# A change to a kernel

A Trainium2 kernel in Tile for eight cores. Each change is traced through the code before it is run; then its result is given, and at the end why.

## The inputs

From the reference program:

~~~python
D_MODEL = 1024
BATCH = 1
SEQ = 1024
DEPTH = 2
N_META = 16
HEAD_DIM = 64
A_Q_HEADS = D_MODEL // HEAD_DIM
A_KV_HEADS = A_Q_HEADS // 4
IDX_HEADS = 8
IDX_DIM = 64
B_HEADS = D_MODEL // HEAD_DIM
D_FF = 4 * D_MODEL
BLOCK = 128
TOPK_MAX = 256
ROPE_THETA = 10000.0
EPS = 1e-6
N_A = DEPTH // 2
N_B = DEPTH - N_A
A_Q_W = A_Q_HEADS * HEAD_DIM
A_KV_W = A_KV_HEADS * HEAD_DIM
IDX_Q_W = IDX_HEADS * IDX_DIM
A_SPLITS = (A_Q_W, A_Q_W + A_KV_W, A_Q_W + 2 * A_KV_W,
            A_Q_W + 2 * A_KV_W + IDX_Q_W, A_Q_W + 2 * A_KV_W + IDX_Q_W + IDX_DIM)
A_IN_W = A_SPLITS[-1] + IDX_HEADS
B_W = B_HEADS * HEAD_DIM
KV_IN_W = 2 * B_W + B_HEADS
kernel_name = "yoco_dsa_fox_hybrid"
_drawn_inputs = setup_float32
def setup_float32(seed: int = 0) -> dict:
    key = jax.random.key(0)
    ks = jax.random.split(key, 18)
    def dense(k, shape, fan_in, scale=1.0):
        return jax.random.normal(k, shape, jnp.float32) * (scale * fan_in ** -0.5)
    def gain(k, shape):
        return 1.0 + 0.02 * jax.random.normal(k, shape, jnp.float32)
    kv_kv = dense(ks[11], (D_MODEL, 2 * B_W), D_MODEL)
    kv_f = dense(ks[17], (D_MODEL, B_HEADS), D_MODEL, 0.25)
    return {
        "x": jax.random.normal(ks[0], (BATCH, SEQ, D_MODEL), jnp.float32),
        "meta_tokens": jax.random.normal(ks[1], (N_META, D_MODEL), jnp.float32),
        "attn_norm": gain(ks[2], (DEPTH, D_MODEL)),
        "mlp_norm": gain(ks[3], (DEPTH, D_MODEL)),
        "mlp_w1": dense(ks[4], (DEPTH, D_MODEL, D_FF), D_MODEL),
        "mlp_w2": dense(ks[5], (DEPTH, D_FF, D_MODEL), D_FF),
        "a_w_in": dense(ks[6], (N_A, D_MODEL, A_IN_W), D_MODEL),
        "a_q_gain": gain(ks[7], (N_A, HEAD_DIM)),
        "a_k_gain": gain(ks[8], (N_A, HEAD_DIM)),
        "a_w_out": dense(ks[9], (N_A, A_Q_W, D_MODEL), A_Q_W),
        "kv_norm": gain(ks[10], (D_MODEL,)),
        "kv_w": jnp.concatenate([kv_kv, kv_f], axis=1),
        "kv_f_bias": jax.random.uniform(ks[12], (B_HEADS,), jnp.float32, 1.0, 4.0),
        "kv_k_gain": gain(ks[13], (HEAD_DIM,)),
        "b_w_q": dense(ks[14], (N_B, D_MODEL, B_W), D_MODEL),
        "b_q_gain": gain(ks[15], (N_B, HEAD_DIM)),
        "b_w_out": dense(ks[16], (N_B, B_W, D_MODEL), B_W),
    }
def setup_float32(seed=0):
    import zlib
    import numpy as np
    out = dict(_drawn_inputs(seed))
    spreads = {}
    factors = {'attn_norm': 3.578,
     'a_q_gain': 8.0,
     'a_k_gain': 8.0,
     'kv_norm': 8.0,
     'kv_k_gain': 8.0,
     'b_q_gain': 8.0}
    for name, (base, spread) in spreads.items():
        noise = np.random.default_rng([zlib.crc32(name.encode()), seed]).standard_normal(out[name].shape)
        drawn = base * np.exp(spread * noise) if base else spread * noise
        out[name] = __import__('jax').numpy.asarray(drawn.astype(out[name].dtype))
    for name, factor in factors.items():
        out[name] = (out[name] * factor).astype(out[name].dtype)
    return out
def setup_inputs():
    return {k: jnp.asarray(v).astype(jnp.bfloat16) for k, v in setup_float32(0).items()}
~~~

## The kernel

This version passes the check below. Parts that the changes do not touch are left out, as marked.

~~~python
from contextlib import ExitStack
import numpy as np
from concourse import mybir
import concourse.bass as bass
F16 = mybir.dt.float16
BF = mybir.dt.bfloat16
F32 = mybir.dt.float32
ALU = mybir.AluOpType
ACT = mybir.ActivationFunctionType
AX = mybir.AxisListType
G8 = [list(range(8))]
DBG = None
EPS = 1e-6
NEG = -1e9
NIT = 8
def input_shard_spec():
    return {}
def _tables():
# ... lines 19 to 42 left out
    blk = np.kron(np.eye(2), np.ones((64, 64))).astype(np.float32) / 64.0
    maskT = np.where(p[:, None] > p[None, :], NEG, 0.0).astype(np.float32)
    mats = np.stack([perm, blk, maskT, maskT.T], axis=1)
    return cs, rw, np.ascontiguousarray(mats)
def kernel(tc, ins, outs):
    nc = tc.nc
    V, S, PL, PE = nc.vector, nc.scalar, nc.gpsimd, nc.tensor
# ... lines 50 to 53 left out
    eye_d = nc.inline_tensor(np.eye(128, dtype=np.float32))
# ... lines 55 to 60 left out
    with ExitStack() as ctx:
# ... lines 62 to 67 left out
        def wload(dst, src, after=None):
            i = nc.sync.dma_start(out=dst, in_=src)
            if len(wchain) >= 2:
                dep(i, wchain[-2], "pace")
            if after is not None:
                dep(i, after, "gate")
            wchain.append(i)
            return i
# ... lines 76 to 82 left out
        eye = eyet[:]
        nc.scalar.dma_start(out=eye, in_=eye_d[:, :])
# ... lines 85 to 91 left out
        wrows = win[0].rearrange("(c p) n -> p c n", p=128)
        nc.sync.dma_start(out=wkiwi[:], in_=wrows[:, :, 2048:2120])
# ... lines 94 to 98 left out
        for hh in range(2):
            nc.sync.dma_start(out=wIv[:, :, 256 * hh : 256 * hh + 256], in_=wrows[:, :, 1536 + 256 * hh : 1792 + 256 * hh])
        rwt = pp.tile([128, 6], F32, name="rwt")
        nc.gpsimd.dma_start(out=rwt[:], in_=rw_d[bass.ds(pid, 1), :, :])
# ... lines 103 to 108 left out
        wKVv = wKV[:].rearrange("p (c n) -> p c n", c=8)
        nc.sync.dma_start(out=wKVv[:, :, 0:256], in_=wrows[:, :, 1024:1280])
        wQ = [wtile(), wtile()]
# ... lines 112 to 114 left out
        def load_w1(l, b, pool="a", after=None):
            t = wtile(pool)
            v = t[:].rearrange("p (c n) -> p c n", c=8)
            wload(v, ins["mlp_w1"][l].rearrange("(c p) n -> p c n", p=128)[:, :, 512 * b : 512 * b + 512], after)
            return v
        def load_w2(l, b, pool="a", after=None):
            t = wtile(pool)
            v = t[:].rearrange("p (f n) -> p f n", f=4)
            wload(v, ins["mlp_w2"][l].rearrange("(f p) n -> p f n", p=128)[:, 4 * b : 4 * b + 4, :], after)
            return v
        def pin(i):
            return tc.keep_in_program_order(i)
# ... lines 127 to 131 left out
        V.tensor_copy(eyeb[:], eye)
# ... lines 133 to 139 left out
        V.memset(epst[:], EPS)
# ... lines 141 to 143 left out
        eyeeps = pp.tile([128, 128], F32, name="eyeeps")
# ... lines 145 to 149 left out
        iot = pp.tile([128, 1040], F32, name="iot")
        def rsqrt_act(dst, src, n, scale=1.0, bias=None):
            S.activation(dst, src, ACT.Ln, scale=scale, bias=epst[:n, :] if bias is None else bias)
            S.activation(dst, dst, ACT.Exp, scale=-0.5)
        with tc.sbuf_pool(name="L0", bufs=1) as p0:
            oT = p0.tile([128, 8, 130], F16, name="oT")
            kT = p0.tile([128, 4, 1040], F16, name="kT")
            vaug = p0.tile([128, 9, 4, 128], F16, name="vaug")
            qhi = p0.tile([128, 16, 130], F16, name="qhi")
            q2 = p0.tile([68, 16, 130], F16, name="q2")
            B = p0.tile([128, 1040], BF, name="B")
            vmall = p0.tile([16, 256], F16, name="vmall")
            k2 = p0.tile([68, 4, 1040], F16, name="k2")
            with tc.sbuf_pool(name="L0i", bufs=1) as pi, tc.psum_pool(name="psA", bufs=4) as ps:
                kiall = pi.tile([128, 8, 260], F16, name="kiall")
                kall = pi.tile([128, 8, 520], F16, name="kall")
                vall = pi.tile([128, 8, 256], F16, name="vall")
                with tc.collective(replica_groups=G8, shared_outs=[kiall[:], kall[:], vall[:], vmall[:]], sems=4) as cc:
                    wps = ps.tile([128, 512], F32, name="wps", tag="sm")
# ... lines 169 to 172 left out
                    jk = pi.tile([128, 1040], BF, name="jk", tag="jk", bufs=2)
                    S.activation(jk[:, 0:1024], xn[:], ACT.Square, accum_out=s2[:, 0:1])
                    jk2 = pi.tile([128, 1040], BF, name="jk2", tag="jk", bufs=2)
                    V.scalar_tensor_tensor(jk2[0:2, 0:1024], xm[:], 1.0, xm[:], ALU.mult, ALU.mult, accum_out=s2[0:2, 1:2])
                    gps = ps.tile([128, 16], BF, name="gps", tag="sm")
                    PE.transpose(gps[:], growA[:], eyeb[0:16, 0:16])
                    V.tensor_copy(gA[:], gps[:])
                    xps = ps.tile([128, 8, 128], BF, name="xps", tag="sm")
                    for c in range(8):
                        PE.transpose(xps[:, c, :], xn[:, c * 128 : (c + 1) * 128], eyeb[:])
                    xmps = ps.tile([128, 8, 2], BF, name="xmps", tag="sm")
# ... lines 184 to 187 left out
                    S.copy(xT[:, 4:8, 0:128], xps[:, 4:8, :])
                    vr = pi.tile([128, 2, 2], F32, name="vr")
                    nt = pi.tile([128, 2], F32, name="nt")
                    dgv = pi.tile([128, 2, 130], F32, name="dgv")
                    PL.memset(dgv[:, :, 128:130], 0.0)
                    def rstat(w_):
                        a = slice(w_, w_ + 1)
                        V.tensor_scalar(vr[:, 0, a], s2[:, a], 1.0 / 1024.0, EPS, ALU.mult, ALU.add)
                        S.activation(vr[:, 1, a], vr[:, 0, a], ACT.Ln)
                        S.activation(vr[:, 1, a], vr[:, 1, a], ACT.Exp, scale=-0.5)
                        V.tensor_tensor(nt[:, a], vr[:, 1, a], vr[:, 1, a], ALU.mult)
                        V.tensor_tensor(nt[:, a], nt[:, a], vr[:, 0, a], ALU.mult)
                        V.tensor_scalar(nt[:, a], nt[:, a], -0.5, 1.5, ALU.mult, ALU.add)
                        V.tensor_tensor(vr[:, 1, a], vr[:, 1, a], nt[:, a], ALU.mult)
                    rstat(0)
                    xhl = pi.tile([128, 2, 8, 130], BF, name="xhl")
                    for c in range(8):
                        S.activation(xhl[:, 0, c, :], xT[:, c, :], ACT.Copy, scale=gA[:, c : c + 1])
                        V.scalar_tensor_tensor(xhl[:, 1, c, :], xT[:, c, :], gA[:, c : c + 1], xhl[:, 0, c, :], ALU.mult, ALU.subtract)
                        if c == 1:
                            rstat(1)
# ... lines 209 to 214 stand in the diff
                            for hl in range(2):
                                i_ = PE.matmul(dst, lhsT=w[:, c, col0 : col0 + ncol], rhs=xhl[:, hl, c, 0:n], start=c == 0 and hl == 0, stop=c == 7 and hl == 1)
                                if pin_ and first is None:
                                    pin(i_)
                                first = first or i_
                        return first
                    kips = ps.tile([64, 130], F32, name="kips", tag="sm")
                    proj(kips[:], wkiwi, 0, 64, 130)
                    vps = ps.tile([128, 2, 130], F32, name="vps", tag="sm")
                    PE.matmul(vps[:], lhsT=onesf[:], rhs=dgv[:], start=True, stop=True)
                    bc = pi.tile([128, 2, 130], F32, name="bc")
                    V.tensor_copy(bc[:], vps[:])
                    vbc, rbc = bc[:, 0, :], bc[:, 1, :]
                    ki32 = pi.tile([64, 130], F32, name="ki32")
                    V.tensor_tensor(ki32[:], kips[:], rbc[0:64, :], ALU.mult)
                    kirot = ps.tile([64, 130], F32, name="kirot", tag="sm")
                    PE.matmul(kirot[:], lhsT=perm[0:64, 0:64], rhs=ki32[:], start=True, stop=True)
                    kia = pi.tile([64, 130], F32, name="kia")
# ... lines 233 to 235 left out
                    V.tensor_tensor(kia[:], kia[:], kib[:], ALU.add)
                    kicat = pi.tile([128, 2, 130], F16, name="kicat")
                    V.tensor_copy(kicat[0:64, 0, :], kia[:])
                    S.copy(kicat[64:128, 0, :], kia[:])
                    V.tensor_tensor(kicat[0:64, 1, :], kia[:], kicat[0:64, 0, :], ALU.subtract)
                    V.tensor_copy(kicat[64:128, 1, :], kicat[0:64, 1, :])
                    inc = cc.remote_dma_broadcast_einops(kiall[:], kicat[:].rearrange("p a f -> p (a f)"), remote_sem=cc.sems[0], repeat="R p f -> S p R f")
                    cc.wait_inc(cc.sems[0], inc, acquire=[kiall[:]])
                    wips = ps.tile([128, 8], F32, name="wips", tag="sm")
# ... lines 245 to 250 left out
                    S.activation(sg[:], wips[:], ACT.Sign)
                    wis = pi.tile([128, 8], F32, name="wis")
                    S.copy(wis[:], wips[:])
# ... lines 254 to 256 left out
                    for p_ in range(2):
                        qp = ps.tile([128, 2, 128], F32, name="qips", tag="lp")
# ... lines 259 to 261 left out
                        S.copy(t_[:], qp[:])
                        qi32.append(t_)
                    for p_ in range(2):
                        qirot = ps.tile([128, 2, 128], F32, name="qirot", tag="lp")
# ... lines 266 to 270 left out
                        V.tensor_tensor(qia[:], qia[:], qib[:], ALU.add)
                        js = slice(2 * p_, 2 * p_ + 2)
                        S.copy(qih[:, js, :], qia[:])
                        V.tensor_tensor(qil[:, js, :], qia[:], qih[:, js, :], ALU.subtract)
                    class Grp:
                        pass
                    def q_proj(n_, chunks, w, E=None):
                        G = Grp()
                        m_ = len(chunks)
                        G.m, G.a = m_, chunks[0]
                        G.p = ps.tile([128, 3, 130], F32, name="qps", tag="sm")
                        for jj, j in enumerate(chunks):
                            proj(G.p[:, jj, :], w[j // 4], 128 * (j % 4), 128, 130, n_ == "q")
                        G.raw = pi.tile([128, 3, 130], F32, name="raw", tag="raw", bufs=3)
                        G.sqt = pi.tile([128, 3, 130], F32, name="sqt", tag="sqt", bufs=3)
                        return G
                    def q_evac(G, g, tag):
                        m_ = G.m
                        pin(S.activation(G.sqt[:, 0:m_, :], G.p[:, 0:m_, :], ACT.Square))
                        pin(S.activation(G.raw[:, 0:m_, :], G.p[:, 0:m_, :], ACT.Copy, scale=g))
                        G.st = ps.tile([128, 3, 130], F32, name="nst", tag=tag)
                        PE.matmul(G.st[:, 0:m_, :], lhsT=blk, rhs=G.sqt[:, 0:m_, :], start=True, stop=False)
                        PE.matmul(G.st[:, 0:m_, :], lhsT=eyeeps[:], rhs=vbc.unsqueeze(1).to_broadcast([128, m_, 130]), start=False, stop=True)
                    def q_norm(G, tag):
                        m_ = G.m
                        scl = G.sqt
                        pin(S.activation(scl[:, 0:m_, :], G.st[:, 0:m_, :], ACT.Ln))
                        pin(S.activation(scl[:, 0:m_, :], scl[:, 0:m_, :], ACT.Exp, scale=-0.5))
                        pin(PL.tensor_tensor(G.raw[:, 0:m_, :], G.raw[:, 0:m_, :], scl[:, 0:m_, :], ALU.mult))
                        G.rt = ps.tile([128, 3, 130], F32, name="nrt", tag=tag)
                        PE.matmul(G.rt[:, 0:m_, :], lhsT=perm, rhs=G.raw[:, 0:m_, :], start=True, stop=True)
                    def q_rope(G):
                        m_ = G.m
                        raw, scl = G.raw[:, 0:m_, :], G.sqt[:, 0:m_, :]
                        pin(S.copy(scl, G.rt[:, 0:m_, :]))
                        pin(PL.tensor_tensor(raw, raw, cst[:, 0:1, :].to_broadcast([128, m_, 130]), ALU.mult))
                        pin(PL.tensor_tensor(scl, scl, cst[:, 1:2, :].to_broadcast([128, m_, 130]), ALU.mult))
                        pin(PL.tensor_tensor(raw, raw, scl, ALU.add))
                    gps2 = ps.tile([128, 28], BF, name="gps2", tag="sm")
                    PE.transpose(gps2[:], grow[:], eyeb[0:28, 0:28])
                    S.copy(gB[:], gps2[:])
                    g8 = pi.tile([128, 1], F32, name="g8")
                    S.activation(g8[:], gB[:, 24:25], ACT.Copy, scale=0.125)
                    PL.tensor_scalar(eyeeps[:], eye, EPS, 1.0, ALU.mult, ALU.mult)
                    PL.iota(iot[:], [[1, 1040]], base=0, channel_multiplier=0, allow_small_or_imprecise_dtypes=True)
                    PL.memset(vaug[:], 1.0)
                    PL.memset(k2[64:68, :, :], 64.0)
                    gk = q_proj("k", (0, 1), [wKVv])
                    q_evac(gk, gB[:, 25:26], "sm")
                    q_norm(gk, "sm")
                    q_rope(gk)
                    kcat = pi.tile([128, 4, 130], F16, name="kcat")
                    kr = gk.raw[:, 0:2, :]
                    k16 = pi.tile([128, 2, 130], F16, name="k16")
                    pin(PL.tensor_copy(k16[:], kr))
                    for e in range(2):
                        pin(PL.tensor_copy(kcat[0:64, e::2, :], k16[64 * e : 64 * e + 64, :, :]))
# ... lines 328 to 341 stand in the diff
                    lpm = [ps.tile([128, 4, 16], F32, name="lpm%d" % e, tag="lp") for e in range(2)]
# ... lines 343 to 360 stand in the diff
                                pin(S.activation(rl[:], lp[e][:], ACT.Relu, scale=aw[:, h : h + 1]))
                                if h == 0:
                                    V.tensor_scalar(acc[:, 16 + a : 528 + a], rl[:], sg[:, 0:1], None, ALU.mult)
                                else:
                                    V.scalar_tensor_tensor(acc[:, 16 + a : 528 + a], rl[:], sg[:, h : h + 1], acc[:, 16 + a : 528 + a], ALU.mult, ALU.add)
                    wload(wKVv[:, :, 256:512], wrows[:, :, 1280:1536], g_ki)
                    for b in range(2):
                        wload(wQ[b][:].rearrange("p (c n) -> p c n", c=8), wrows[:, :, 512 * b : 512 * b + 512])
                    wload(wf[:], kvr[:, :, 2048:2064])
                    wload(fbb[:], ins["kv_f_bias"].rearrange("(h o) -> h o", o=1))
                    wload(mats[:, 2:4, :], mats_d[:, 2:4, :])
                    wO = [wtile(), wtile()]
                    for b in range(2):
# ... lines 374 to 486 stand in the diff
                pin(S.activation(neyeb[:], eye, ACT.Copy, scale=-1.0))
                pin(S.copy(blkb[:], blk))
                pin(S.copy(fb[:], fbb[:]))
            wp2 = ctx.enter_context(tc.sbuf_pool(name="wpool2", bufs=5, side="right"))
            wpools["b"] = wp2
            w2 += [load_w2(0, b, "b") for b in range(0, 5)]
            with tc.sbuf_pool(name="L0a", bufs=2) as pa, tc.psum_pool(name="psB", bufs=2) as ps:
                eye4 = pa.tile([128, 4, 128], BF, name="eye4", bufs=1)
                V.tensor_copy(eye4[:], eyeb[:].unsqueeze(1).to_broadcast([128, 4, 128]))
                junk = pa.tile([128, 1024], BF, name="junk", bufs=1)
                def max_pass(g):
                    m4 = pa.tile([128, 4], F32, name="m4")
                    msp = ps.tile([128, 4, 16], F32, name="msp", tag="st", bufs=6)
                    for hh in range(4):
                        PE.matmul(msp[:, hh, :], lhsT=qhi[:, 4 * g + hh, 0:128], rhs=kT[:, g, 0:16], start=True, stop=True)
                    mt = pa.tile([128, 4, 16], F32, name="mt")
                    V.tensor_tensor(mt[:], msp[:], B[:, 0:16].unsqueeze(1).to_broadcast([128, 4, 16]), ALU.add)
                    mt2 = pa.tile([128, 4], F32, name="mt2")
                    V.tensor_reduce(mt2[:], mt[:], AX.X, ALU.max)
                    for hh in range(4):
                        for a in range(2):
                            sp = ps.tile([128, 512], F32, name="sp", tag="st", bufs=6)
                            PE.matmul(sp[:], lhsT=qhi[:, 4 * g + hh, 0:128], rhs=kT[:, g, 16 + 512 * a : 528 + 512 * a], start=True, stop=True)
                            prev = mt2 if a == 0 else m4
                            V.tensor_tensor_reduce(out=junk[:, 0:512], in0=sp[:], in1=B[:, 16 + 512 * a : 528 + 512 * a], scale=1.0, scalar=prev[:, hh : hh + 1], op0=ALU.add, op1=ALU.max, accum_out=m4[:, hh : hh + 1])
# ... lines 512 to 518 left out
                    V.tensor_tensor(q2[64:68, 4 * g : 4 * g + 4, 0:128], mtp[:].unsqueeze(1).to_broadcast([4, 4, 128]), eyet[0:4, 0:4].unsqueeze(2).to_broadcast([4, 4, 128]), ALU.mult)
                def attend(g):
                    pv = ps.tile([128, 4, 128], F32, name="pv", tag="pv", bufs=2)
                    for ch in range(9):
# ... lines 523 to 528 left out
                        PE.matmul(sv, lhsT=kT[:, g, c0 : c0 + nk], rhs=qhi[:, 4 * g : 4 * g + 4, q0:128], start=True, stop=False)
                        PE.matmul(sv, lhsT=B[:, c0 : c0 + nk], rhs=eye4[:, :, q0:128], start=False, stop=False)
                        PE.matmul(sv, lhsT=k2[:, g, c0 : c0 + nk], rhs=q2[:, 4 * g : 4 * g + 4, q0:128], start=False, stop=True)
                        pt = pa.tile([128, 4, 128], BF, name="pt", bufs=4)
                        S.activation(pt[0:nk, :, q0:128], sv, ACT.Exp)
                        PE.matmul(pv[:, :, q0:128], lhsT=vaug[0:nk, ch, g, :], rhs=pt[0:nk, :, q0:128], start=ch == 0, stop=ch == 8)
# ... lines 535 to 537 left out
                    S.activation(rl4[:], rl4[:], ACT.Exp, scale=-1.0)
                    for e in range(2):
                        V.tensor_tensor(oT[64 * e : 64 * e + 64, 2 * g : 2 * g + 2, 0:128], pv[0:64, e::2, :], rl4[:, e::2, :], ALU.mult)
                def meta_queries():
                    mm = pa.tile([8, 16], F32, name="mm")
                    V.tensor_scalar(mm[:], iot[0:8, 0:16], rwt[0:8, 3:4], NEG, ALU.is_gt, ALU.mult)
                    qmh = pa.tile([128, 32], F16, name="qmh")
                    V.tensor_copy(qmh[:].rearrange("p (h t) -> p h t", t=2), qhi[:, :, 128:130])
                    qml = pa.tile([64, 32], F16, name="qml")
                    V.tensor_copy(qml[:].rearrange("p (h t) -> p h t", t=2), q2[0:64, :, 128:130])
                    psm = ps.tile([8, 4, 16], F32, name="psm", tag="st", bufs=6)
                    for g in range(4):
                        PE.matmul(psm[:, g, :], lhsT=qmh[:, 8 * g : 8 * g + 8], rhs=kT[:, g, 0:16], start=True, stop=False)
                        PE.matmul(psm[:, g, :], lhsT=qml[:, 8 * g : 8 * g + 8], rhs=kT[0:64, g, 0:16], start=False, stop=True)
                    sm = pa.tile([8, 4, 16], F32, name="sm")
                    V.tensor_tensor(sm[:], psm[:], mm[:].unsqueeze(1).to_broadcast([8, 4, 16]), ALU.add)
                    mxm = pa.tile([8, 4], F32, name="mxm")
                    V.tensor_reduce(mxm[:], sm[:], AX.X, ALU.max)
                    V.tensor_tensor(sm[:], sm[:], mxm[:].unsqueeze(2).to_broadcast([8, 4, 16]), ALU.subtract)
                    S.activation(sm[:], sm[:], ACT.Exp)
                    V.tensor_reduce(mxm[:], sm[:], AX.X, ALU.add)
                    V.reciprocal(mxm[:], mxm[:])
                    pmn = pa.tile([8, 4, 16], F16, name="pmn")
                    V.tensor_tensor(pmn[:], sm[:], mxm[:].unsqueeze(2).to_broadcast([8, 4, 16]), ALU.mult)
# ... lines 562 to 567 left out
                    for g in range(4):
                        PE.matmul(pvm[:, g, :, :], lhsT=vmall[:, 64 * g : 64 * g + 64], rhs=pmts[:, g, :], start=True, stop=True)
# ... lines 570 to 577 left out
                if DBG:
                    DBG(tc, "oT", oT[:]); DBG(tc, "kT", kT[:]); DBG(tc, "qhi", qhi[:]); DBG(tc, "B", B[:])
                for a in range(0, 8, 2):
# ... lines 581 to 584 left out
                    V.tensor_tensor(hT[:, a : a + 2, :], op[:], xT[:, a : a + 2, :], ALU.add)
# ... lines 586 to 613 left out
        def load_cols(src):
            r_ = []
            for b in range(2):
                t = wtile()
                tv = t[:].rearrange("p (c n) -> p c n", c=8)
                wload(tv, src[:, :, 512 * b : 512 * b + 512])
                r_.append(tv)
# ... lines 621 to 625 left out
        for b in range(2):
            wload(wO1[b][:].rearrange("p (c n) -> p c n", c=4), ins["b_w_out"][0].rearrange("(c p) n -> p c n", p=128)[:, 4 * b : 4 * b + 4, :])
        with tc.sbuf_pool(name="M0", bufs=1) as pm, tc.psum_pool(name="psC", bufs=4) as ps:
            zT = mlp_up(pm, ps, 0, 130, w1)
            for a in range(0, 8, 2):
# ... lines 631 to 634 left out
                V.tensor_tensor(hT[:, a : a + 2, :], yp[:], hT[:, a : a + 2, :], ALU.add)
        if DBG:
            DBG(tc, "hT1", hT[:])
        with tc.sbuf_pool(name="L1", bufs=1) as p1:
            kall = p1.tile([128, 8, 130], F16, name="kall1")
            qall = p1.tile([128, 8, 128], F16, name="qall1")
            vall = p1.tile([128, 8, 130], F16, name="vall1")
# ... lines 642 to 646 left out
            PL.memset(va1[:], 1.0)
# ... lines 648 to 651 left out
            PL.memset(sel48[:], 0.0)
            for hl in range(2):
                V.tensor_scalar(sel48[32 * hl : 32 * hl + 16, :], rwt[0:16, 4:6], 16.0, None, ALU.mult)
            PL.memset(one16[:], 1.0)
            cbt = p1.tile([128, 2, 1040], F32, name="cbt")
            nck = p1.tile([128, 9, 2], F32, name="nck")
            with tc.collective(replica_groups=G8, shared_outs=[kall[:], qall[:], vall[:], lall[:], oall[:]], sems=5) as cc:
                with tc.sbuf_pool(name="L1a", bufs=1) as pa, tc.psum_pool(name="psD", bufs=3) as ps:
# ... lines 660 to 667 left out
                    def projT(dst, w, j, src, n):
                        for c in range(8):
                            PE.matmul(dst, lhsT=w[j // 4][:, c, 128 * (j % 4) : 128 * (j % 4) + 128], rhs=src[:, c, 0:n], start=c == 0, stop=c == 7)
                    def qkproj(w, src, n, g, send):
                        for grp in ((0, 1, 2), (3, 4, 5), (6, 7)):
                            m_ = len(grp)
                            kp = ps.tile([128, 3, 130], F32, name="kp1", tag="mm")
                            for jj, j in enumerate(grp):
                                projT(kp[:, jj, 0:n], w, j, src, n)
# ... lines 677 to 696 left out
                    inc = cc.remote_dma_broadcast_einops(lall[:], ab[:], remote_sem=cc.sems[3], repeat="R p f -> S p R f")
                    cc.wait_inc(cc.sems[3], inc, acquire=[lall[:]])
                    inc = cc.remote_dma_broadcast_einops(kall[:], ksend[:], remote_sem=cc.sems[0], rearrange="R p S f -> S p R f")
                    cc.wait_inc(cc.sems[0], inc, acquire=[kall[:]])
                    qsend = pa.tile([128, 8, 128], F16, name="qsend")
                    qkproj(wQ1, uq, 128, g8q[:], qsend)
                    inc = cc.remote_dma_broadcast_einops(qall[:], qsend[:], remote_sem=cc.sems[1], rearrange="R p S f -> S p R f")
                    cc.wait_inc(cc.sems[1], inc, acquire=[qall[:]])
                    vsend = pa.tile([128, 8, 130], F16, name="vsend")
                    for grp in ((0, 1, 2), (3, 4, 5), (6, 7)):
                        m_ = len(grp)
# ... lines 708 to 711 left out
                    inc = cc.remote_dma_broadcast_einops(vall[:], vsend[:], remote_sem=cc.sems[2], rearrange="R p S f -> S p R f")
                    cc.wait_inc(cc.sems[2], inc, acquire=[vall[:]])
                    def order(dst, src, meta=True):
                        if meta:
                            i_ = V.tensor_copy(dst[:, 16:1040].rearrange("p (k R i) -> p k R i", k=8, R=8), src[:, :, 0:128].rearrange("p R (k i) -> p k R i", k=8))
# ... lines 717 to 757 left out
                with tc.sbuf_pool(name="L1b", bufs=2) as pa, tc.psum_pool(name="psE", bufs=2) as ps:
# ... lines 759 to 825 left out
                    inc = cc.remote_dma_broadcast_einops(oall[:], osend[:], remote_sem=cc.sems[4], rearrange="R p S f -> S p R f")
                    cc.wait_inc(cc.sems[4], inc, acquire=[oall[:]])
# ... lines 828 to 838 left out
        with tc.sbuf_pool(name="M1", bufs=1) as pm, tc.psum_pool(name="psG", bufs=3) as ps:
# ... lines 840 to 842 left out
            with tc.collective(replica_groups=G8, shared_outs=[yall[:]], sems=len(pieces)) as cc:
# ... lines 844 to 851 left out
                for pi_, (a, b) in enumerate(pieces):
# ... lines 853 to 857 left out
                    inc = cc.remote_dma_broadcast_einops(yv[pi_], ys[:, 0 : b - a], remote_sem=cc.sems[pi_], repeat="R p f -> S p R f")
                    cc.wait_inc(cc.sems[pi_], inc, acquire=[yv[pi_]])
                    for k in range(8):
                        (nc.sync if k % 2 else nc.scalar).dma_start(out=ov[k, :, :, a:b], in_=yv[pi_][16 * k : 16 * k + 16])
~~~

## The check

Each version is built for the chip and then run in the instruction-level simulator with its race detector on. The run must end, and the outputs must be finite and agree with the reference within bounds. A version can fail by a data race, a semaphore race, a deadlock, NaN or inf, wrong values, a read of memory that it has not written, or a refusal by the build. The simulator fills memory that was never written with NaN and refuses most reads of bytes that still belong to an earlier tile. Tile gives a tile its slot at its first write; tiles of one tag take their slots in the order in which the code first writes them, while other ready work may be reordered; a deadlock over slots is found when the kernel is built.

## Change 1, to the kernel above

~~~diff
--- before.py
+++ after.py
@@ -209,6 +209,8 @@
                     for w_ in range(2):
                         V.tensor_scalar(dgv[:, w_, 0:128], eye, vr[:, w_, 0:1], None, ALU.mult)
                         V.tensor_scalar(dgv[0:2, w_, 128:130], eyet[0:2, 0:2], vr[0:2, w_, 1:2], None, ALU.mult)
+                    cb = pi.tile([128, 1040], BF, name="cb")
+                    V.tensor_scalar(cb[:], iot[:], rwt[:, 0:1], -1e30, ALU.is_gt, ALU.mult)
                     def proj(dst, w, col0, ncol, n, pin_=False):
                         first = None
                         for c in range(8):
@@ -328,14 +330,11 @@
                         pin(PL.tensor_tensor(kcat[64:128, e::2, :], kr[64 * e : 64 * e + 64, :, :], k16[64 * e : 64 * e + 64, :, :], ALU.subtract))
                     inc = cc.remote_dma_broadcast_einops(kall[:], kcat[:].rearrange("p g t -> p (g t)"), remote_sem=cc.sems[1], repeat="R p f -> S p R f")
                     cc.wait_inc(cc.sems[1], inc, acquire=[kall[:]])
-                    def reorder(eng, dst, src, a):
-                        i_ = eng.tensor_copy(dst[:, 16:1040].rearrange("p (k R i) -> p k R i", k=8, R=8), src[:, :, a : a + 128].rearrange("p R (k i) -> p k R i", k=8))
-                        eng.tensor_copy(dst[:, 0:16].rearrange("p (R i) -> p R i", R=8), src[:, :, a + 128 : a + 130])
-                        return i_
-                    kih = pi.tile([128, 1040], F16, name="kih")
-                    kil = pi.tile([128, 1040], F16, name="kil")
-                    g_ki = reorder(V, kih, kiall, 0)
-                    reorder(V, kil, kiall, 130)
+                    for g in range(4):
+                        pin(PL.tensor_copy(kT[:, g, 16:1040].rearrange("p (k R i) -> p k R i", k=8, R=8), kall[:, :, 130 * g : 130 * g + 128].rearrange("p R (k i) -> p k R i", k=8)))
+                        pin(PL.tensor_copy(kT[:, g, 0:16].rearrange("p (R i) -> p R i", R=8), kall[:, :, 130 * g + 128 : 130 * g + 130]))
+                    nc.sync.dma_start(out=k2[0:64, :, :], in_=kT[0:64, :, :])
+                    kih, kil = [(kiall[:, :, a : a + 128].rearrange("p R (k i) -> p k R i", k=8), kiall[:, :, a + 128 : a + 130]) for a in (0, 130)]
                     accw = pi.tile([128, 1048], F32, name="accw")
                     acc = accw[:, 0:1040]
                     terms = ((qih, kih), (qih, kil), (qil, kih))
@@ -343,18 +342,22 @@
                     for j in range(4):
                         for i_, (qq, kk) in enumerate(terms):
                             for e in range(2):
-                                PE.matmul(lpm[e][:, j, :], lhsT=qq[64 * e : 64 * e + 64, j, :], rhs=kk[64 * e : 64 * e + 64, 0:16], start=i_ == 0, stop=i_ == 2)
+                                g_ki = PE.matmul(lpm[e][:, j, :], lhsT=qq[64 * e : 64 * e + 64, j, :], rhs=kk[1][64 * e : 64 * e + 64], start=i_ == 0, stop=i_ == 2)
                     lr = pi.tile([128, 8, 16], F32, name="lr")
                     for e in range(2):
                         V.tensor_scalar(lr[:, e::2, :], lpm[e][:], 0.0, None, ALU.max)
                     V.tensor_tensor(lr[:], lr[:], wis[:].unsqueeze(2).to_broadcast([128, 8, 16]), ALU.mult)
                     V.tensor_reduce(acc[:, 0:16], lr[:].rearrange("p h k -> p k h"), AX.X, ALU.add)
+                    wQv = [w_[:].rearrange("p (c n) -> p c n", c=8) for w_ in wQ]
+                    gq = []
                     for j in range(4):
                         for a in (0, 512):
+                            if j == 3 and a == 0:
+                                gq.append(q_proj("q", (0, 1, 2), wQv))
                             lp = [ps.tile([128, 512], F32, name="lp%d" % e, tag="lp") for e in range(2)]
                             for i_, (qq, kk) in enumerate(terms):
                                 for e in range(2):
-                                    PE.matmul(lp[e][:], lhsT=qq[64 * e : 64 * e + 64, j, :], rhs=kk[64 * e : 64 * e + 64, 16 + a : 528 + a], start=i_ == 0, stop=i_ == 2)
+                                    PE.matmul(lp[e][:], lhsT=qq[64 * e : 64 * e + 64, j, :], rhs=kk[0][64 * e : 64 * e + 64, a // 128 : a // 128 + 4], start=i_ == 0, stop=i_ == 2)
                             for e in range(2):
                                 h = 2 * j + e
                                 rl = pi.tile([128, 512], F32, name="rl", tag="t4", bufs=3)
@@ -374,113 +377,104 @@
                         wload(wO[b][:].rearrange("p (c n) -> p c n", c=4), ins["a_w_out"][0].rearrange("(c p) n -> p c n", p=128)[:, 4 * b : 4 * b + 4, :])
                     w1 = [load_w1(0, b) for b in range(8)]
                     w2 = []
-                    wQv = [w_[:].rearrange("p (c n) -> p c n", c=8) for w_ in wQ]
-                    gq = [q_proj("q", ch_, wQv) for ch_ in ((0, 1, 2), (3, 4, 5), (6, 7))]
+                    gq += [q_proj("q", ch_, wQv) for ch_ in ((3, 4, 5), (6, 7))]
                     vs = pi.tile([128, 256], F16, name="vs")
                     vms = pi.tile([2, 256], F16, name="vms")
                     vev = []
                     def v_evac():
                         for (d_, p_, s_) in vev:
                             pin(S.activation(d_, p_, ACT.Copy, scale=s_))
+                        inc = cc.remote_dma_broadcast_einops(vall[:], vs[:], remote_sem=cc.sems[2], repeat="R (k i) f -> S (R i) k f", sizes=dict(k=8, i=16))
+                        cc.wait_inc(cc.sems[2], inc, acquire=[vall[:]])
+                        inc = cc.remote_dma_broadcast_einops(vmall[:], vms[:], remote_sem=cc.sems[3], repeat="R p f -> S (R p) f")
+                        cc.wait_inc(cc.sems[3], inc, acquire=[vmall[:]])
                     for (dst, a, b, n, col) in ((vs, 0, 128, 128, 0), (vms, 128, 130, 2, 1)):
                         vp = ps.tile([128, 256], F32, name="vp", tag="lp")
                         for c in range(8):
                             for hl in range(2):
                                 PE.matmul(vp[0:n, :], lhsT=xhl[:, hl, c, a:b], rhs=wKVv[:, c, 256:512], start=c == 0 and hl == 0, stop=c == 7 and hl == 1)
                         vev.append((dst[:], vp[0:n, :], vr[0:n, 1, col : col + 1]))
-                    v_evac()
-                    inc = cc.remote_dma_broadcast_einops(vall[:], vs[:], remote_sem=cc.sems[2], repeat="R (k i) f -> S (R i) k f", sizes=dict(k=8, i=16))
-                    cc.wait_inc(cc.sems[2], inc, acquire=[vall[:]])
-                    inc = cc.remote_dma_broadcast_einops(vmall[:], vms[:], remote_sem=cc.sems[3], repeat="R p f -> S (R p) f")
-                    cc.wait_inc(cc.sems[3], inc, acquire=[vmall[:]])
-                def q_write(G):
-                    m_ = G.m
-                    for e in range(2):
-                        qs = slice(2 * G.a + e, 2 * (G.a + m_), 2)
-                        src = G.raw[64 * e : 64 * e + 64, 0:m_, :]
-                        pin(PL.tensor_copy(qhi[64 * e : 64 * e + 64, qs, :], src))
-                        pin(PL.tensor_tensor(q2[0:64, qs, :], src, qhi[64 * e : 64 * e + 64, qs, :], ALU.subtract))
-                def q_dup(G):
-                    m_ = G.m
-                    for e in range(2):
-                        qs = slice(2 * G.a + e, 2 * (G.a + m_), 2)
-                        pin(S.copy(qhi[64 - 64 * e : 128 - 64 * e, qs, :], G.raw[64 * e : 64 * e + 64, 0:m_, :]))
-                def reord(g):
-                    pin(reorder(PL, kT[:, g, :], kall, 130 * g))
-                hooks = {
-                    0: [lambda: q_evac(gq[2], g8[:], "lp"), lambda: reord(0), lambda: reord(1), lambda: reord(2), lambda: reord(3)],
-                    1: [lambda: q_norm(gq[0], "sm")],
-                    2: [lambda: q_norm(gq[1], "sm")],
-                    3: [lambda: q_norm(gq[2], "sm")],
-                    4: [lambda: q_rope(gq[0])],
-                    5: [lambda: q_rope(gq[1]), lambda: q_write(gq[0])],
-                    6: [lambda: q_rope(gq[2]), lambda: q_write(gq[1])],
-                    7: [lambda: q_dup(gq[0]), lambda: q_write(gq[2])],
-                }
-                q_evac(gq[0], g8[:], "lp")
-                q_evac(gq[1], g8[:], "lp")
-                cb = pi.tile([128, 1040], BF, name="cb", tag="jk", bufs=2)
-                PL.tensor_scalar(cb[:], iot[:], rwt[:, 0:1], -1e30, ALU.is_gt, ALU.mult)
-                lo = pi.tile([128, 1], F32, name="lo")
-                V.tensor_reduce(lo[:], acc, AX.X, ALU.min)
-                sc = pi.tile([128, 1048], F32, name="sc")
-                V.memset(sc[:, 1040:1048], 3e30)
-                mx = pi.tile([128, 1], F32, name="mx")
-                V.tensor_tensor_reduce(out=sc[:, 0:1040], in0=acc, in1=cb[:], scale=1.0, scalar=-3e38, op0=ALU.add, op1=ALU.max, accum_out=mx[:])
-                w0 = pi.tile([128, 1], F32, name="w0")
-                V.tensor_tensor(w0[:], mx[:], lo[:], ALU.subtract)
-                V.tensor_scalar(w0[:], w0[:], 1.0001, 1e-20, ALU.mult, ALU.add)
-                wst = pi.tile([128, NIT, 2], F32, name="wst")
-                wk1 = pi.tile([128, NIT, 2], F32, name="wk1")
-                for it in range(NIT):
-                    f = 3.0 ** -(it + 1)
-                    PL.memset(wst[:, it, 0:1], f)
-                    PL.memset(wst[:, it, 1:2], 2 * f)
-                    PL.memset(wk1[:, it, :], f)
-                V.tensor_scalar(wst[:], wst[:], w0[:], None, ALU.mult)
-                V.tensor_scalar(wk1[:], wk1[:], w0[:], None, ALU.mult)
-                tt = pi.tile([128, 2], F32, name="tt", tag="tt", bufs=2)
-                V.tensor_scalar(tt[:], wst[:, 0, :], lo[:], None, ALU.add)
-                jA = pi.tile([128, 1040], BF, name="jA", tag="jk", bufs=2)
-                jB = pi.tile([128, 1040], BF, name="jB", tag="jk", bufs=2)
-                for it in range(NIT):
-                    cnt = pi.tile([128, 2], F32, name="cnt", tag="cnt", bufs=2)
-                    V.tensor_scalar(jA[:], sc[:, 0:1040], tt[:, 0:1], -256.0, ALU.is_lt, ALU.add, accum_out=cnt[:, 0:1])
-                    pin(S.activation(jB[:], sc[:, 0:1040], ACT.Sign, scale=-1.0, bias=tt[:, 1:2], accum_out=cnt[:, 1:2]))
-                    for hk in hooks.get(it, []):
-                        hk()
-                    cj = pi.tile([128, 2], F32, name="cj", tag="cj", bufs=2)
-                    step = pi.tile([128, 1], F32, name="step", tag="step", bufs=2)
-                    V.scalar_tensor_tensor(cj[:], cnt[:], 528.0, wk1[:, it, :], ALU.is_lt, ALU.mult, accum_out=step[:])
-                    if it + 1 < NIT:
-                        tt = pi.tile([128, 2], F32, name="tt", tag="tt", bufs=2)
-                        V.tensor_scalar(tt[:], wst[:, it + 1, :], step[:], lo[:], ALU.add, ALU.add)
-                    lo2 = pi.tile([128, 1], F32, name="lo2", tag="lo2", bufs=2)
-                    V.tensor_tensor(lo2[:], lo[:], step[:], ALU.add)
-                    lo = lo2
-                hi = pi.tile([128, 1], F32, name="hi")
-                V.tensor_scalar(hi[:], lo[:], wk1[:, NIT - 1, 0:1], rwt[:, 2:3], ALU.add, ALU.min)
-                m1 = pi.tile([128, 1040], BF, name="m1", tag="jk", bufs=2)
-                chi = pi.tile([128, 1], F32, name="chi")
-                V.tensor_scalar(m1[:], sc[:, 0:1040], hi[:], 0.0, ALU.is_ge, ALU.add, accum_out=chi[:])
-                mw = pi.tile([128, 1040], BF, name="mw", tag="jk", bufs=2)
-                V.tensor_scalar(mw[:], m1[:], -NEG, NEG, ALU.mult, ALU.add)
-                V.scalar_tensor_tensor(sc[:, 0:1040], m1[:], -2e30, sc[:, 0:1040], ALU.mult, ALU.add)
-                v8 = pi.tile([128, 8], F32, name="v8")
-                V.max(v8[:], sc[:, 0:1040])
-                r8 = pi.tile([128, 1], F32, name="r8")
-                V.tensor_scalar(r8[:], chi[:], -1.0, 256.0, ALU.mult, ALU.add)
-                V.tensor_tensor(r8[:], r8[:], rwt[:, 1:2], ALU.min)
-                g8v = pi.tile([128, 8], F32, name="g8v")
-                V.tensor_scalar(g8v[:], iot[:, 0:8], r8[:], 6e30, ALU.is_ge, ALU.mult)
-                V.scalar_tensor_tensor(v8[:], g8v[:], -3e30, v8[:], ALU.add, ALU.max)
-                s3 = accw
-                V.match_replace(s3[:], v8[:], sc[:], 9e30)
-                V.scalar_tensor_tensor(B[:], s3[:, 0:1040], 5e30, mw[:], ALU.is_lt, ALU.mult)
-                q_dup(gq[1])
-                q_dup(gq[2])
-                for g in range(4):
-                    pin(S.copy(k2[0:64, g, :], kT[0:64, g, :]))
+                    def q_write(G):
+                        m_ = G.m
+                        for e in range(2):
+                            qs = slice(2 * G.a + e, 2 * (G.a + m_), 2)
+                            src = G.raw[64 * e : 64 * e + 64, 0:m_, :]
+                            pin(PL.tensor_copy(qhi[64 * e : 64 * e + 64, qs, :], src))
+                            pin(PL.tensor_tensor(q2[0:64, qs, :], src, qhi[64 * e : 64 * e + 64, qs, :], ALU.subtract))
+                    def q_dup(G):
+                        m_ = G.m
+                        for e in range(2):
+                            qs = slice(2 * G.a + e, 2 * (G.a + m_), 2)
+                            pin(S.copy(qhi[64 - 64 * e : 128 - 64 * e, qs, :], G.raw[64 * e : 64 * e + 64, 0:m_, :]))
+                    hooks = {
+                        0: [lambda: q_evac(gq[1], g8[:], "lp")],
+                        1: [lambda: q_norm(gq[0], "sm"), lambda: q_evac(gq[2], g8[:], "lp")],
+                        2: [lambda: q_norm(gq[1], "sm")],
+                        3: [lambda: q_rope(gq[0]), lambda: q_norm(gq[2], "sm")],
+                        4: [lambda: v_evac(), lambda: q_write(gq[0])],
+                        5: [lambda: q_rope(gq[1]), lambda: q_write(gq[1])],
+                        6: [lambda: q_rope(gq[2]), lambda: q_write(gq[2])],
+                        7: [lambda: q_dup(gq[0])],
+                    }
+                    q_evac(gq[0], g8[:], "lp")
+                    lo = pi.tile([128, 1], F32, name="lo")
+                    V.tensor_reduce(lo[:], acc, AX.X, ALU.min)
+                    sc = pi.tile([128, 1048], F32, name="sc")
+                    V.memset(sc[:, 1040:1048], 3e30)
+                    mx = pi.tile([128, 1], F32, name="mx")
+                    V.tensor_tensor_reduce(out=sc[:, 0:1040], in0=acc, in1=cb[:], scale=1.0, scalar=-3e38, op0=ALU.add, op1=ALU.max, accum_out=mx[:])
+                    w0 = pi.tile([128, 1], F32, name="w0")
+                    V.tensor_tensor(w0[:], mx[:], lo[:], ALU.subtract)
+                    V.tensor_scalar(w0[:], w0[:], 1.0001, 1e-20, ALU.mult, ALU.add)
+                    wst = pi.tile([128, NIT, 2], F32, name="wst")
+                    wk1 = pi.tile([128, NIT, 2], F32, name="wk1")
+                    for it in range(NIT):
+                        f = 3.0 ** -(it + 1)
+                        PL.memset(wst[:, it, 0:1], f)
+                        PL.memset(wst[:, it, 1:2], 2 * f)
+                        PL.memset(wk1[:, it, :], f)
+                    V.tensor_scalar(wst[:], wst[:], w0[:], None, ALU.mult)
+                    V.tensor_scalar(wk1[:], wk1[:], w0[:], None, ALU.mult)
+                    tt = pi.tile([128, 2], F32, name="tt", tag="tt", bufs=2)
+                    V.tensor_scalar(tt[:], wst[:, 0, :], lo[:], None, ALU.add)
+                    jA = pi.tile([128, 1040], BF, name="jA", tag="jk", bufs=2)
+                    jB = pi.tile([128, 1040], BF, name="jB", tag="jk", bufs=2)
+                    for it in range(NIT):
+                        cnt = pi.tile([128, 2], F32, name="cnt", tag="cnt", bufs=2)
+                        V.tensor_scalar(jA[:], sc[:, 0:1040], tt[:, 0:1], -256.0, ALU.is_lt, ALU.add, accum_out=cnt[:, 0:1])
+                        pin(S.activation(jB[:], sc[:, 0:1040], ACT.Sign, scale=-1.0, bias=tt[:, 1:2], accum_out=cnt[:, 1:2]))
+                        for hk in hooks.get(it, []):
+                            hk()
+                        cj = pi.tile([128, 2], F32, name="cj", tag="cj", bufs=2)
+                        step = pi.tile([128, 1], F32, name="step", tag="step", bufs=2)
+                        V.scalar_tensor_tensor(cj[:], cnt[:], 528.0, wk1[:, it, :], ALU.is_lt, ALU.mult, accum_out=step[:])
+                        if it + 1 < NIT:
+                            tt = pi.tile([128, 2], F32, name="tt", tag="tt", bufs=2)
+                            V.tensor_scalar(tt[:], wst[:, it + 1, :], step[:], lo[:], ALU.add, ALU.add)
+                        lo2 = pi.tile([128, 1], F32, name="lo2", tag="lo2", bufs=2)
+                        V.tensor_tensor(lo2[:], lo[:], step[:], ALU.add)
+                        lo = lo2
+                    hi = pi.tile([128, 1], F32, name="hi")
+                    V.tensor_scalar(hi[:], lo[:], wk1[:, NIT - 1, 0:1], rwt[:, 2:3], ALU.add, ALU.min)
+                    m1 = pi.tile([128, 1040], BF, name="m1", tag="jk", bufs=2)
+                    chi = pi.tile([128, 1], F32, name="chi")
+                    V.tensor_scalar(m1[:], sc[:, 0:1040], hi[:], 0.0, ALU.is_ge, ALU.add, accum_out=chi[:])
+                    mw = pi.tile([128, 1040], BF, name="mw", tag="jk", bufs=2)
+                    V.tensor_scalar(mw[:], m1[:], -NEG, NEG, ALU.mult, ALU.add)
+                    V.scalar_tensor_tensor(sc[:, 0:1040], m1[:], -2e30, sc[:, 0:1040], ALU.mult, ALU.add)
+                    v8 = pi.tile([128, 8], F32, name="v8")
+                    V.max(v8[:], sc[:, 0:1040])
+                    r8 = pi.tile([128, 1], F32, name="r8")
+                    V.tensor_scalar(r8[:], chi[:], -1.0, 256.0, ALU.mult, ALU.add)
+                    V.tensor_tensor(r8[:], r8[:], rwt[:, 1:2], ALU.min)
+                    g8v = pi.tile([128, 8], F32, name="g8v")
+                    V.tensor_scalar(g8v[:], iot[:, 0:8], r8[:], 6e30, ALU.is_ge, ALU.mult)
+                    V.scalar_tensor_tensor(v8[:], g8v[:], -3e30, v8[:], ALU.add, ALU.max)
+                    s3 = accw
+                    V.match_replace(s3[:], v8[:], sc[:], 9e30)
+                    V.scalar_tensor_tensor(B[:], s3[:, 0:1040], 5e30, mw[:], ALU.is_lt, ALU.mult)
+                    q_dup(gq[1])
+                    q_dup(gq[2])
                 PL.tensor_copy(vaug[:, 1:9, :, 0:64], vall[:].rearrange("p k (g d) -> p k g d", g=4))
                 PL.tensor_copy(vaug[0:16, 0, :, 0:64], vmall[:].rearrange("p (g d) -> p g d", g=4))
                 pin(S.copy(eyeh[:], eye))
~~~

### Trace

1. The diff, in order.
 - Hunk 1: adds `cb` (pool `pi`, own tag, 1040 BF) and a Vector `tensor_scalar` that reads `iot` and `rwt`. It stands before `def proj`.
 - Hunk 2a: drops `reorder`, `kih` and `kil`. Eight Pool copies now build `kT` from `kall`, followed by a sync DMA `kT[0:64]` to `k2[0:64]`. The names `kih, kil` become views of `kiall`.
 - Hunk 2b: the `lpm` matmuls read `kk[1]`, and `g_ki` becomes the last of them.
 - Hunk 2c: `wQv` and `gq` move ahead of the score loop. `q_proj("q", (0, 1, 2), wQv)` is called at `j == 3 and a == 0`. The `lp` matmuls read `kk[0]`.
 - Hunk 3: `v_evac` and its two broadcasts go into hook 4, and the search, the hooks and `B` move inside the collective. The old `cb` (tag `jk`) and the ScalarE `k2` copies go.

2. Views of `kiall`. For a = 0 the rearranged `kiall[:, :, 0:128]` has dims p, k=8, R=8, i=16. Slice `a // 128 : a // 128 + 4` gives k 0..3 at a = 0 and k 4..7 at a = 512, so 4·8·16 = 512 columns in order (k, R, i). The old copy wrote columns 16 + (k, R, i), so the old slice `16 + a : 528 + a` holds the same columns. The tail view `[:, :, 128:130]` gives 8·2 = 16 columns for `lpm`, and the low part at a = 130 ends at 260, the width. Partitions come from dim 0 with `64 * e : 64 * e + 64` on both operands. Values and shapes agree; the arrival is ordered by `acquire=[kiall[:]]` on `cc.sems[0]`.

3. `kT` and `k2`. The Pool copies read `kall[:, :, 130 * g : 130 * g + 130]`; at g = 3 the last column is 519 of 520. They follow the `wait_inc` on `cc.sems[1]` with `acquire=[kall[:]]`. All operands are SBUF, which Pool may reach. The DMA to `k2[0:64, :, :]` moves F16 to F16, so no cast arises for a hardware-queue DMA. `PL.memset(k2[64:68, :, :], 64.0)` touches other partitions. The DMA reads tiles whose writers precede it in the program, so Tile places the wait. Closed.

4. Who writes `iot` before `cb`? The new line is `V.tensor_scalar(cb[:], iot[:], rwt[:, 0:1], -1e30, ALU.is_gt, ALU.mult)`, located just after the `dgv` loop, before `proj` is defined. `iot` is declared as `pp.tile([128, 1040], F32, name="iot")`, which writes nothing. The write printed is `PL.iota(iot[:], [[1, 1040]], ...)`, standing between `PL.tensor_scalar(eyeeps[:], ...)` and `PL.memset(vaug[:], 1.0)`, after the `q_rope` definition and about a hundred lines below. The diff leaves that line in place. In the earlier version `cb` was built after the score phase, so `iota` preceded it.

5. Can scheduling turn that order round? Dependencies are taken from the access history in the order of the program. At the `cb` instruction no printed writer of `iot` stands in the history, so no read-after-write edge to the later `iota` arises; the later `iota` becomes a write after a read, so it must follow `cb`. The read therefore comes first on every schedule. Between the declaration of `iot` and the new line, lines 169 to 172 and 184 to 187 are left out; the verdict does not guess at them. `rwt`, the other operand, is loaded by the gpsimd DMA near the start, so it is written. The read of 128 × 1040 fp32 elements of `iot` meets memory nobody has written.

6. Who writes `wQ[0]` before the moved `q_proj`? With chunks (0, 1, 2), `w[j // 4]` is `w[0]` for each, at columns 0:128, 128:256 and 256:384, chunk c = 0..7. The call comes at the trip j = 3, a = 0 of the score loop. The load is `wload(wQ[b][:].rearrange(...), wrows[:, :, 512 * b : 512 * b + 512])`, printed after the score loop beside the `wKVv[:, :, 256:512]` load. Formerly `gq` followed that load. Now the matmuls read `wQ[0]` ahead of its printed writer, and the load becomes a write after a read. `wQ = [wtile(), wtile()]` only allocates; lines 112 to 114 are left out, yet the visible load would be redundant if the data were there. This is a second read before a write, by the same reasoning as step 5.

7. `g_ki` as a PE instruction. `wload(wKVv[:, :, 256:512], ..., g_ki)` only takes an edge from the matmul. The last assignment is at j = 3, i_ = 2, e = 1, before the loads are issued, so no cycle is made. Closed.

8. PSUM slots with the moved hooks. Tags `sm` and `lp` have 4 slots each. In `lp`, first writes run: the two `vp`, `st` of gq[0], then `st` of gq[1] in hook 0. That fills four, with the `vp` pair held until `v_evac` in hook 4. In hook 1 `q_norm(gq[0])` reads the first `st` and frees it before `q_evac(gq[2])` writes its `st`; `q_norm(gq[1])` follows in hook 2. For `sm`, the three `G.p` take three slots; gq[0]'s is read before the search, gq[1]'s in hook 0, gq[2]'s in hook 1, while the `nrt` tiles number three and the first is read in hook 3. No trip needs a fifth slot.

9. Can hook order hide a stale read? `q_write(gq[0])` in hook 4 follows `q_rope(gq[0])` in hook 3, and `q_write(gq[2])` follows its rope in hook 6. `q_dup(gq[0])` in hook 7 reads `raw` alone. All three groups finish before the pool closes, `raw` having bufs=3 against gk's earlier tile; the first q group waits for gk's last reader, `kcat`, which is ahead of it. Closed.

10. `v_evac` in hook 4 sends `vs` and `vms` with `sems[2]` and `sems[3]`, one increment and one wait each, and `vaug` is filled after the collective from the acquired tiles. No semaphore gains another user.

11. Weighing. The layout of the scores, slots and semaphores hold up. Two reads stand ahead of their printed writers: `iot` for `cb`, and `wQ[0]` for the first q projection. Each is fixed by program order, so it occurs on every schedule, and the one for `cb` comes first in the code. The forecast is a refusal on the read of unwritten memory, met before any NaN could matter in an output.

Verdict before the run: it reads memory that it has not written, or goes out of bounds (chance of passing: 3 in 100).

### Result

The version read memory that it had not written, or went out of bounds.

~~~text
concourse.bass_interp.WorkerFailure: Worker process crashed during simulation: 1 (exit code 1), 2 (exit code 1), 3 (exit code 1), 4 (exit code 1), 5 (exit code 1), 6 (exit code 1), 7 (exit code 1), 8 (exit code 1)
Worker 1 raised RuntimeError: Attempt to read data for sbuf tensor iot_163 (id: 35) accessed memory that's uninitialized
(The other workers' errors are in this exception's `raised`, and on stderr.)
~~~

## Trying a fix

Step 4 found it: the message's `iot_163` is the tile `iot`, which `cb` reads above `PL.iota`. Step 6's same slip, `wQ[0]`, needs mending too. Moving both writers ahead of their readers keeps the early `cb` and the early q projection; `g_ki` exists by then.

~~~diff
--- before.py
+++ after.py
@@ -210,4 +210,5 @@
                         V.tensor_scalar(dgv[:, w_, 0:128], eye, vr[:, w_, 0:1], None, ALU.mult)
                         V.tensor_scalar(dgv[0:2, w_, 128:130], eyet[0:2, 0:2], vr[0:2, w_, 1:2], None, ALU.mult)
+                    PL.iota(iot[:], [[1, 1040]], base=0, channel_multiplier=0, allow_small_or_imprecise_dtypes=True)
                     cb = pi.tile([128, 1040], BF, name="cb")
                     V.tensor_scalar(cb[:], iot[:], rwt[:, 0:1], -1e30, ALU.is_gt, ALU.mult)
@@ -315,5 +316,4 @@
                     S.activation(g8[:], gB[:, 24:25], ACT.Copy, scale=0.125)
                     PL.tensor_scalar(eyeeps[:], eye, EPS, 1.0, ALU.mult, ALU.mult)
-                    PL.iota(iot[:], [[1, 1040]], base=0, channel_multiplier=0, allow_small_or_imprecise_dtypes=True)
                     PL.memset(vaug[:], 1.0)
                     PL.memset(k2[64:68, :, :], 64.0)
@@ -349,4 +349,7 @@
                     V.tensor_tensor(lr[:], lr[:], wis[:].unsqueeze(2).to_broadcast([128, 8, 16]), ALU.mult)
                     V.tensor_reduce(acc[:, 0:16], lr[:].rearrange("p h k -> p k h"), AX.X, ALU.add)
+                    wload(wKVv[:, :, 256:512], wrows[:, :, 1280:1536], g_ki)
+                    for b in range(2):
+                        wload(wQ[b][:].rearrange("p (c n) -> p c n", c=8), wrows[:, :, 512 * b : 512 * b + 512])
                     wQv = [w_[:].rearrange("p (c n) -> p c n", c=8) for w_ in wQ]
                     gq = []
@@ -367,7 +370,4 @@
                                 else:
                                     V.scalar_tensor_tensor(acc[:, 16 + a : 528 + a], rl[:], sg[:, h : h + 1], acc[:, 16 + a : 528 + a], ALU.mult, ALU.add)
-                    wload(wKVv[:, :, 256:512], wrows[:, :, 1280:1536], g_ki)
-                    for b in range(2):
-                        wload(wQ[b][:].rearrange("p (c n) -> p c n", c=8), wrows[:, :, 512 * b : 512 * b + 512])
                     wload(wf[:], kvr[:, :, 2048:2064])
                     wload(fbb[:], ins["kv_f_bias"].rearrange("(h o) -> h o", o=1))
~~~

Both reads now follow their writers in program order, so Tile orders them. The chain of `wload` calls keeps its order, no tile is added, and the gate `g_ki` precedes every moved load, so no cycle is seen. The slot count of step 8 is unchanged. What remains is a fault that the first read hid, in the `kiall` views as matmul operands or in the hooks; the build accepted both, which makes a pass likely. Chance of passing: 77 in 100.

The patched version passed the check.

The run confirms that the two moves suffice in the simulator (not run on a chip). It tested neither alone, so the `wQ` part is not proven. The patch cures the fault and keeps the early `cb`, the early projection and the hooks. The `wKVv` half and `wQ[1]` were not needed at that point; they move along and keep the order of the `wload` chain. No printed place is left to mend.

## Why change 1 failed

The description of Tile decides it: dependencies come from the access history in program order, so a writer that stands below its reader is ordered after it. Before the change, `cb` was built after the score phase and `gq` after its loads, which kept both reads behind their writers.

A chip would be harmed too (not run): `cb` is added to the scores through `in1=cb[:]`, so its mask would come from whatever bytes its source held.

The trace in hindsight. The forecast was right, and steps 4 and 5 decided it. Step 9 is false in "the first q group waits for gk's last reader": tag `raw` has `bufs=3`, so `gk` and the first two q groups fill three slots, and it is `gq[2]` that needs one returned. The verdict does not rest on that. Steps 5 and 6 each touch left-out lines; the message bears out step 5, while step 6 went unreported. The patched version loads `wQ` before the projection, which fits step 6 but does not test it alone. It retains the `kiall` views, the Pool `kT` copies and the hooks, so the doubts closed in steps 2, 3, 8 and 10 caused no failure in the simulator.

To carry over. When a consumer is moved earlier in a Tile kernel, find the writer of every operand above its new place. A declaration gives no data, and a writer left below is ordered after the read.
